# Sample-state retention spread over twice the slots, later group-norm slots, and the hand-over from the slot loop to the branch projections on the tensor engine

A Trainium2 kernel in raw Bass, reviewed for correctness before it was run.

## The reference

~~~python
import math
import jax, jax.numpy as jnp
from jax import lax
import numpy as np
D_MODEL = 2048
BATCH = 1
SEQ = 512
DEPTH = 1
DEC_BATCH = 8
DEC_SEQ = 8
PAST_LEN = 2048
PAGE_SIZE = 128
HEAD_DIM_A = 64
N_HEADS_A = D_MODEL // 128
N_KV_A = N_HEADS_A // 4
GROUP_A = N_HEADS_A // N_KV_A
WINDOW = 128
ATTN_BLOCK = 128
N_HEADS_R = 8
DK_R = D_MODEL // (4 * N_HEADS_R)
DV_R = 2 * DK_R
RET_CHUNK = 128
PEER_HEADS = 8
N_KEYS = 128
N_EXPERTS = N_KEYS * N_KEYS
PEER_TOPK = 16
D_KEY = 256
D_KEY_HALF = D_KEY // 2
PEER_BLOCK = 128
PLE_DIM = 256
ROPE_THETA = 10000.0
EPS = 1e-6
NEG_INF = -1e30
IN_SIZES = (N_HEADS_A * HEAD_DIM_A, N_KV_A * HEAD_DIM_A, N_KV_A * HEAD_DIM_A,
            N_HEADS_R * DK_R, N_HEADS_R * DK_R, N_HEADS_R * DV_R, N_HEADS_R * DV_R,
            D_MODEL, D_MODEL)
IN_COLS = sum(IN_SIZES)
kernel_name = "hybrid_swa_retention_peer_step"
def _rms_norm(x, g):
    xf = x.astype(jnp.float32)
    y = xf * lax.rsqrt(jnp.mean(xf * xf, axis=-1, keepdims=True) + EPS)
    return (y * g.astype(jnp.float32)).astype(x.dtype)
def _rope(x, pos):
    d = x.shape[-1]
    inv = ROPE_THETA ** (-jnp.arange(0, d, 2, dtype=jnp.float32) / d)
    ang = pos.astype(jnp.float32)[:, None] * inv[None, :]
    cos = jnp.cos(ang)[:, None, :]
    sin = jnp.sin(ang)[:, None, :]
    xf = x.astype(jnp.float32)
    x1, x2 = xf[..., : d // 2], xf[..., d // 2:]
    return jnp.concatenate([x1 * cos - x2 * sin, x2 * cos + x1 * sin], axis=-1).astype(x.dtype)
def _sink_window_attention(q, k, v, q_pos, k_pos, sinks):
    s = jnp.einsum('bnqkgd,bnskd->bnkgqs', q, k).astype(jnp.float32) * (q.shape[-1] ** -0.5)
    diff = q_pos[:, :, None] - k_pos[:, None, :]
    ok = (diff >= 0) & (diff <= WINDOW) & (k_pos[:, None, :] >= 0)
    s = jnp.where(ok[None, :, None, None], s, NEG_INF)
    sink = sinks.astype(jnp.float32)[None, None, :, :, None, None]
    m = jnp.maximum(s.max(axis=-1, keepdims=True), sink)
    e = jnp.exp(s - m)
    p = e / (e.sum(axis=-1, keepdims=True) + jnp.exp(sink - m))
    return jnp.einsum('bnkgqs,bnskd->bnqkgd', p.astype(v.dtype), v)
def _retention(q, k, v, s0):
    Bn, T, H, _ = q.shape
    dv = v.shape[-1]
    C = math.gcd(T, RET_CHUNK)
    NC = T // C
    log_g = jnp.log1p(-jnp.exp2(-5.0 - jnp.arange(H, dtype=jnp.float32)))
    i = jnp.arange(C, dtype=jnp.float32)
    diff = i[:, None] - i[None, :]
    intra = jnp.where(diff[None] >= 0, jnp.exp(jnp.maximum(diff, 0.0)[None] * log_g[:, None, None]), 0.0)
    cross = jnp.exp((i + 1.0)[:, None] * log_g[None, :])
    kdec = jnp.exp((C - 1.0 - i)[:, None] * log_g[None, :])
    cdec = jnp.exp(C * log_g)
    def to_chunks(a):
        return a.astype(jnp.float32).reshape(Bn, NC, C, H, a.shape[-1]).transpose(1, 0, 2, 3, 4)
    def step(s, qkv):
        qc, kc, vc = qkv
        att = jnp.einsum('bihd,bjhd->bhij', qc, kc) * intra[None]
        o = (jnp.einsum('bhij,bjhv->bihv', att, vc)
             + jnp.einsum('bihd,bhdv->bihv', qc, s) * cross[None, :, :, None])
        s = s * cdec[None, :, None, None] + jnp.einsum('bjhd,bjhv->bhdv', kc * kdec[None, :, :, None], vc)
        return s, o
    s_fin, o = lax.scan(step, s0.astype(jnp.float32), (to_chunks(q), to_chunks(k), to_chunks(v)))
    o = o.transpose(1, 0, 2, 3, 4).reshape(Bn, T, H, dv)
    return o, s_fin.astype(s0.dtype)
def _peer(h, w_query, sub_keys, u_tab, v_tab):
    T = h.shape[0]
    qry = (h @ w_query).reshape(T, PEER_HEADS, 2, D_KEY_HALF)
    sc = jnp.einsum('thpc,pnc->thpn', qry, sub_keys).astype(jnp.float32)
    top_s, top_i = lax.top_k(sc, PEER_TOPK)
    comb = (top_s[:, :, 0, :, None] + top_s[:, :, 1, None, :]).reshape(T, PEER_HEADS, PEER_TOPK * PEER_TOPK)
    cidx = (top_i[:, :, 0, :, None] * N_KEYS + top_i[:, :, 1, None, :]).reshape(T, PEER_HEADS, PEER_TOPK * PEER_TOPK)
    best_s, best_j = lax.top_k(comb, PEER_TOPK)
    eidx = jnp.take_along_axis(cidx, best_j, axis=-1)
    gate = jax.nn.softmax(best_s, axis=-1)
    nblk = -(-T // PEER_BLOCK)
    pad = nblk * PEER_BLOCK - T
    hp = jnp.pad(h, ((0, pad), (0, 0))).reshape(nblk, PEER_BLOCK, D_MODEL)
    ip = jnp.pad(eidx, ((0, pad), (0, 0), (0, 0))).reshape(nblk, PEER_BLOCK, PEER_HEADS, PEER_TOPK)
    gp = jnp.pad(gate, ((0, pad), (0, 0), (0, 0))).reshape(nblk, PEER_BLOCK, PEER_HEADS, PEER_TOPK)
    def blk(args):
        hb, ib, gb = args
        u = u_tab[ib]
        a = jnp.einsum('bd,bhkd->bhk', hb, u).astype(jnp.float32)
        a = jax.nn.gelu(a, approximate=False) * gb
        return jnp.einsum('bhk,bhkd->bd', a.astype(v_tab.dtype), v_tab[ib])
    out = lax.map(blk, (hp, ip, gp)).reshape(nblk * PEER_BLOCK, D_MODEL)[:T]
    return out.astype(h.dtype)
def _layer(x, pe, pos0, k_buf, v_buf, s0, ln1, w_in, sinks, ln_ret, w_br_a, w_br_r, w_o,
           ln2, w_query, sub_keys, peer_u, peer_v, ln_ple, w_ple_gate, w_ple_proj):
    Bn, T, _ = x.shape
    pos = pos0 + jnp.arange(T, dtype=jnp.int32)
    h = _rms_norm(x, ln1)
    offs = [sum(IN_SIZES[:j]) for j in range(1, len(IN_SIZES))]
    q_a, k_a, v_a, q_r, k_r, v_r, g_r, gate_a, gate_r = jnp.split(h @ w_in, offs, axis=-1)
    q_a = _rope(q_a.reshape(Bn, T, N_HEADS_A, HEAD_DIM_A), pos).reshape(Bn, T, N_KV_A, GROUP_A, HEAD_DIM_A)
    k_a = _rope(k_a.reshape(Bn, T, N_KV_A, HEAD_DIM_A), pos)
    v_a = v_a.reshape(Bn, T, N_KV_A, HEAD_DIM_A)
    if k_buf is None:
        NB = T // ATTN_BLOCK
        qb = q_a.reshape(Bn, NB, ATTN_BLOCK, N_KV_A, GROUP_A, HEAD_DIM_A)
        kb = k_a.reshape(Bn, NB, ATTN_BLOCK, N_KV_A, HEAD_DIM_A)
        vb = v_a.reshape(Bn, NB, ATTN_BLOCK, N_KV_A, HEAD_DIM_A)
        k_ctx = jnp.concatenate([jnp.concatenate([jnp.zeros_like(kb[:, :1]), kb[:, :-1]], axis=1), kb], axis=2)
        v_ctx = jnp.concatenate([jnp.concatenate([jnp.zeros_like(vb[:, :1]), vb[:, :-1]], axis=1), vb], axis=2)
        q_pos = pos.reshape(NB, ATTN_BLOCK)
        k_pos = q_pos[:, :1] - ATTN_BLOCK + jnp.arange(2 * ATTN_BLOCK, dtype=jnp.int32)[None, :]
        new_k, new_v = k_a[:, -WINDOW:], v_a[:, -WINDOW:]
    else:
        k_all = jnp.concatenate([k_buf.astype(k_a.dtype), k_a], axis=1)
        v_all = jnp.concatenate([v_buf.astype(v_a.dtype), v_a], axis=1)
        qb, k_ctx, v_ctx = q_a[:, None], k_all[:, None], v_all[:, None]
        q_pos = pos[None, :]
        k_pos = (pos0 - WINDOW + jnp.arange(WINDOW + T, dtype=jnp.int32))[None, :]
        new_k, new_v = k_all[:, -WINDOW:], v_all[:, -WINDOW:]
    o_a = _sink_window_attention(qb, k_ctx, v_ctx, q_pos, k_pos, sinks.reshape(N_KV_A, GROUP_A))
    br_a = o_a.reshape(Bn, T, N_HEADS_A * HEAD_DIM_A) @ w_br_a
    q_r = _rope(q_r.reshape(Bn, T, N_HEADS_R, DK_R), pos)
    k_r = _rope(k_r.reshape(Bn, T, N_HEADS_R, DK_R), pos) * (DK_R ** -0.5)
    v_r = v_r.reshape(Bn, T, N_HEADS_R, DV_R)
    o_r, s_new = _retention(q_r, k_r, v_r, s0)
    mu = o_r.mean(axis=-1, keepdims=True)
    var = jnp.mean((o_r - mu) ** 2, axis=-1, keepdims=True)
    o_r = (o_r - mu) * lax.rsqrt(var + EPS) * ln_ret.astype(jnp.float32).reshape(N_HEADS_R, DV_R)
    o_r = o_r.reshape(Bn, T, N_HEADS_R * DV_R).astype(x.dtype) * jax.nn.silu(g_r)
    br_r = o_r @ w_br_r
    x = x + (jax.nn.sigmoid(gate_a) * br_a + jax.nn.sigmoid(gate_r) * br_r) @ w_o
    h2 = _rms_norm(x, ln2)
    x = x + _peer(h2.reshape(Bn * T, D_MODEL), w_query, sub_keys, peer_u, peer_v).reshape(Bn, T, D_MODEL)
    x = x + jax.nn.sigmoid(_rms_norm(x, ln_ple) @ w_ple_gate) * (pe @ w_ple_proj)
    return x, new_k, new_v, s_new
def setup_inputs(seed: int = 0) -> dict:
    key = jax.random.key(seed)
    ks = jax.random.split(key, 24)
    f = jnp.float32
    nrm = lambda k, shape, s=1.0: jax.random.normal(k, shape, f) * s
    gain = lambda k, shape: 1.0 + 0.02 * jax.random.normal(k, shape, f)
    return {
        "x_prompt": nrm(ks[0], (BATCH, SEQ, D_MODEL)),
        "x_sample": nrm(ks[1], (DEC_BATCH, DEC_SEQ, D_MODEL)),
        "cache_k_win": nrm(ks[2], (DEPTH, DEC_BATCH, WINDOW, N_KV_A, HEAD_DIM_A)),
        "cache_v_win": nrm(ks[3], (DEPTH, DEC_BATCH, WINDOW, N_KV_A, HEAD_DIM_A)),
        "state_ret": nrm(ks[4], (DEPTH, DEC_BATCH, N_HEADS_R, DK_R, DV_R)),
        "p_prompt": nrm(ks[5], (DEPTH, BATCH, SEQ, PLE_DIM)),
        "p_sample": nrm(ks[6], (DEPTH, DEC_BATCH, DEC_SEQ, PLE_DIM)),
        "ln1": gain(ks[7], (DEPTH, D_MODEL)),
        "w_in": nrm(ks[8], (DEPTH, D_MODEL, IN_COLS), D_MODEL ** -0.5),
        "attn_sinks": nrm(ks[9], (DEPTH, N_HEADS_A), 0.5),
        "ln_ret": gain(ks[10], (DEPTH, N_HEADS_R * DV_R)),
        "w_branch_attn": nrm(ks[11], (DEPTH, N_HEADS_A * HEAD_DIM_A, D_MODEL), (N_HEADS_A * HEAD_DIM_A) ** -0.5),
        "w_branch_ret": nrm(ks[12], (DEPTH, N_HEADS_R * DV_R, D_MODEL), (N_HEADS_R * DV_R) ** -0.5),
        "w_out": nrm(ks[13], (DEPTH, D_MODEL, D_MODEL), D_MODEL ** -0.5),
        "ln2": gain(ks[14], (DEPTH, D_MODEL)),
        "w_peer_query": nrm(ks[15], (DEPTH, D_MODEL, PEER_HEADS * D_KEY), D_MODEL ** -0.5),
        "peer_sub_keys": nrm(ks[16], (DEPTH, 2, N_KEYS, D_KEY_HALF), D_KEY_HALF ** -0.5),
        "peer_u": nrm(ks[17], (DEPTH, N_EXPERTS, D_MODEL), D_MODEL ** -0.5),
        "peer_v": nrm(ks[18], (DEPTH, N_EXPERTS, D_MODEL), PEER_HEADS ** -0.5),
        "ln_ple": gain(ks[19], (DEPTH, D_MODEL)),
        "w_ple_gate": nrm(ks[20], (DEPTH, D_MODEL, D_MODEL), D_MODEL ** -0.5),
        "w_ple_proj": nrm(ks[21], (DEPTH, PLE_DIM, D_MODEL), PLE_DIM ** -0.5),
        "ln_final": gain(ks[22], (D_MODEL,)),
    }
def reference(x_prompt, x_sample, cache_k_win, cache_v_win, state_ret, p_prompt, p_sample,
              ln1, w_in, attn_sinks, ln_ret, w_branch_attn, w_branch_ret, w_out, ln2,
              w_peer_query, peer_sub_keys, peer_u, peer_v, ln_ple, w_ple_gate, w_ple_proj, ln_final):
    xp, xs = x_prompt, x_sample
    kp_l, vp_l, sp_l, ks_l, vs_l, ss_l = [], [], [], [], [], []
    for i in range(DEPTH):
        lw = (ln1[i], w_in[i], attn_sinks[i], ln_ret[i], w_branch_attn[i], w_branch_ret[i], w_out[i],
              ln2[i], w_peer_query[i], peer_sub_keys[i], peer_u[i], peer_v[i],
              ln_ple[i], w_ple_gate[i], w_ple_proj[i])
        s0 = jnp.zeros((xp.shape[0], N_HEADS_R, DK_R, DV_R), xp.dtype)
        xp, kp, vp, sp = _layer(xp, p_prompt[i], 0, None, None, s0, *lw)
        xs, kn, vn, sn = _layer(xs, p_sample[i], PAST_LEN, cache_k_win[i], cache_v_win[i], state_ret[i], *lw)
        kp_l.append(kp); vp_l.append(vp); sp_l.append(sp)
        ks_l.append(kn); vs_l.append(vn); ss_l.append(sn)
    y_prompt = _rms_norm(xp, ln_final)
    y_sample = _rms_norm(xs, ln_final)
    return (y_prompt, y_sample, jnp.stack(kp_l), jnp.stack(vp_l), jnp.stack(sp_l),
            jnp.stack(ks_l), jnp.stack(vs_l), jnp.stack(ss_l))
_drawn_inputs = setup_inputs
def setup_inputs(seed=0):
    import zlib
    import numpy as np
    out = dict(_drawn_inputs(seed))
    spreads = {}
    factors = {'attn_sinks': 31.979, 'ln_ret': 11.412, 'ln_ple': 200.0, 'ln_final': 22.543, 'ln2': 9.599}
    for name, (base, spread) in spreads.items():
        noise = np.random.default_rng([zlib.crc32(name.encode()), seed]).standard_normal(out[name].shape)
        drawn = base * np.exp(spread * noise) if base else spread * noise
        out[name] = __import__('jax').numpy.asarray(drawn.astype(out[name].dtype))
    for name, factor in factors.items():
        out[name] = (out[name] * factor).astype(out[name].dtype)
    return out
~~~

## The kernel before

This version passed the check below.

Parts that the change does not touch are left out, as marked.

~~~python
from contextlib import ExitStack, contextmanager
import numpy as np
import concourse.bass as bass
from concourse import mybir
F32 = mybir.dt.float32
F32R = mybir.dt.float32r
U32 = mybir.dt.uint32
ALU = mybir.AluOpType
ACT = mybir.ActivationFunctionType
AX = mybir.AxisListType
P = 128
D = 2048
KD = D // P
NP_TOK, NB_S, NS_S = 512, 8, 8
T = NP_TOK + NB_S * NS_S
TH = T // 2
TT = 5
ROWS = [P] * 4 + [T - 4 * P]
HA, KVA, DA = 16, 4, 64
HR, DKR, DVR = 8, 64, 128
PH, NK, TOPK = 8, 128, 16
PAST = 2048
EPS = 1e-6
QA, KA, VA, QR, KR, VR = 0, 8, 10, 12, 16, 20
N_FEAT = 28
ROPE = [*range(QA, KA + 2), *range(QR, KR + 4)]
VALUES = [VA, VA + 1, *range(VR, VR + 8)]
N_KEEP = 18
GR, GA, GB = 0, 8, 24
N_SPILL = 40
B_IN = 0
B_BR = B_IN + (N_FEAT + N_SPILL) * 2
B_O = B_BR + KD * 2
B_Q = B_O + KD * 2
B_U = B_Q + KD * 2
NCHUNK = NK
GRP = 4
NG = NCHUNK // GRP
GT = 32
NGT = T // GT
NPRE = NG
PRE = NPRE * GRP
TX = 32
TG = P + TX
GR_X = 5
NK_G = GR_X * TX
TD = T - TG
ND = TD // GT
UA = 24
UG = 4 * ND
B_PG = B_U + 2 * NCHUNK
N_BLOCKS = B_PG + 36
W_V = B_U + 2 * NCHUNK
NV = 8 * NG
SKIP = NV
A_IN, A_BR = 0, N_FEAT
A_O = A_BR + 2 * KD
A_Q = A_O + KD
A_PG = A_Q + KD
R_IN, R_U = 0, N_SPILL
R_PG = R_U + NCHUNK
SCALE = DA ** -0.5
N_H0 = 4
N_HF = 6
N_SLOT = 2 * N_SPILL
S_RET, S_SMP, S_MEAN, S_ROOT, S_PAIR = 42, 58, 62, 71, 72
def kept(f):
    return f if f < VA else KA + 2 + 2 * (f % 4) + (f >= KR)
def item(s, first, n):
    return s - first if 0 <= s - first < n else None
class Chain:
    def __init__(self, eng, sem):
        self.eng, self.sem, self.n, self.loops = eng, sem, 0, []
    def did(self, ins):
        ins.then_inc(self.sem, 1)
        self.n += 1
    def wait(self, back=0):
        v = self.n - back
        for reg, per in self.loops:
            v = reg * per + v
        self.eng.wait_ge(self.sem, v)
    @contextmanager
    def loop(self, count, per):
        with self.eng.Fori(0, count) as i:
            start = self.n
            self.loops.append((i, per))
# ... lines 87 to 97 left out
def build(nc, d, o):
    ctx = ExitStack()
    with ctx:
        base = (nc.sbuf_base + 63) // 64 * 64
        limit = base + nc.sbuf_bytes_remaining - 64
        def at(name, shape, dt, offset):
            size = 4
            for s in shape[1:]:
                size *= s
            assert offset % 4 == 0 and base + offset + size <= limit, (name, offset, size, limit - base)
            return nc.alloc_sbuf_tensor_at(name, shape, dt, offset=base + offset)
        def run(start, *items):
# ... lines 110 to 117 left out
        TB = T * 4
# ... lines 119 to 202 left out
        v_rows = nc.dram_tensor("v_rows", (NK * NK, D), F32, kind="Internal").ap()
# ... lines 204 to 214 left out
        PS = ctx.enter_context(nc.psum_tensor("PS", [P, 8, 512], F32))
        def ring_a(t):
            return PS[:, 2 * (t % 2):2 * (t % 2) + 2, 0:TH]
        def ring_f(t):
            return PS[:, 2 * t:2 * t + 2, 0:TH] if t < 4 else ring_a(t)
        def ring_b(t):
            return PS[:, 4 + 2 * (t % 2):6 + 2 * (t % 2), 0:TH]
        names = """raw0 raw1 hi lo used free_a free_b vt const ones x0 x1 x2 x3 x4 x5 x6 x7 x_again s0 s0_out gn0 gn1 gab0 gab1 gin0 gin1
# ... lines 223 to 225 left out
            rt_mm rt_at rt_qx rt_o rt_of rt_sf ro_c st_mm st_at st_kb st_o st_of st_s st_sf
            gn_h gn_mu gn_dd gn_q gn_v gn_vv gn_rt gn_rs gn_b gn_s gn_x gn_hi gn_done gsig
            tabf tabr tabn smalls ck0 ck1 cv0 cv1
            oah oab m_done sc_mm sc_f ft_x ft_e ft_g tr_g trf_g oh g_mm g_ev gat ahi a_rdy pas asp0 asp1 gl0 gl1
            v_raw0 v_raw1 v_raw2 v_raw3 v_hi v_lo v_used v_free relaid index el0 el1 row0 row1 row2 row3 row4
            a_sel axpy gx_t gx sqd ssq summed sgm xl yd""".split()
        S = {n: ctx.enter_context(nc.semaphore("s_" + n)) for n in names}
        s_raw = [S["raw0"], S["raw1"]]
# ... lines 234 to 236 left out
        def _(sp):
# ... lines 238 to 271 left out
            def values(g, loops=(), more=True):
                bl = [(r, 8 * n) for r, n in loops]
                for j in range(8):
                    if more and j == 0:
                        sp.wait_ge(S["gat"], at_step(GRP * (g + 1), [(r, GRP * n) for r, n in loops]))
                        gated_inputs(g + 2, g % 2, loops)
# ... lines 278 to 302 left out
        def _(pool):
# ... lines 304 to 340 left out
            def states(t):
                pool.dma_start(s0[t][:], d["state"][:, t]).then_inc(S["s0"], 16)
            def new_state(t):
                pool.wait_ge(S["st_sf"], 2 * t + 2)
                pool.dma_start(o["s_smp"][:, t], s0[t][:]).then_inc(S["s0_out"], 16)
            def gates(p):
                for h in (2 * p, 2 * p + 1):
                    pool.dma_start(gn_g[p % 2][:, h % 2], d["spill"][GR + h]).then_inc(S[f"gn{p % 2}"], 16)
            def oa_low(h):
                pool.wait_ge(S["oah"], h + 1)
                nc.gpsimd.tensor_tensor(oa_lo[:, h], o_a[:, h], oa_hi[:, h].bitcast(F32), ALU.subtract
                                        ).then_inc(S["oab"], 1)
            for t in range(N_SPILL):
# ... lines 354 to 360 left out
                    if b < 4:
                        keys(b + 4)
                    cached(b + 2)
                    if b < 4:
                        keys(b + 5)
                    cached(b + 3)
                if t == 19:
                    pool.wait_ge(S["bs_mm"], NB_S)
                    pool.wait_ge(S["kv_out"], 32)
                    states(0)
                    pool.dma_start(intra_s[:], d["intra_s"]).then_inc(S["tabn"], 16)
                    pool.wait_ge(S["bs_t"], NB_S)
                    states(1)
                    pool.wait_ge(S["bs_o"], NB_S)
                    states(2)
                    pool.wait_ge(S["bs_m"], NB_S)
                    states(3)
                if t == 28:
                    pool.wait_ge(S["rt_sf"], 16)
                    pool.dma_start(o["s_pr"], s_prompt[:]).then_inc(S["sp_out"], 16)
                    new_state(0)
                    new_state(1)
                if t == 29:
                    new_state(2)
                    new_state(3)
                if t == 31:
                    pool.wait_ge(S["s0_out"], 64)
                    for u in range(2):
                        pool.wait_ge(S[f"spill{u}"], 16 * 4)
                    gates(0)
                    gates(1)
                if 31 <= t < 35:
                    oa_low(2 * (t - 31))
                    oa_low(2 * (t - 31) + 1)
                if t in (35, 36):
                    pool.wait_ge(S["gn_x"], 2 * (t - 34))
                    gates(t - 33)
            for u in range(2):
                pool.wait_ge(S[f"spill{u}"], 16 * (N_SPILL // 2))
            pool.wait_ge(S["gn_rs"], 1)
            pool.wait_ge(S["gn_b"], HR)
            for u in range(2):
                for r in range(2):
                    pool.dma_start(g_ab[:, u, r], d["spill"][u + (GA if r == 0 else GB)]).then_inc(S[f"gab{u}"], 16)
            with pool.Fori(1, KD // 2) as i:
                for u in range(2):
                    pool.wait_ge(S["m_done"], i * 2 + (u - 1))
                    for r in range(2):
                        pool.dma_start(g_ab[:, u, r], d["spill"][i * 2 + (u + (GA if r == 0 else GB))]
                                       ).then_inc(S[f"gab{u}"], 16)
            pool.wait_ge(s_used, B_O)
            pool.dma_start(x[:], d["xT"]).then_inc(S["x_again"], 16)
            def split(b, loops=()):
                pool.wait_ge(s_hi, at_step(b + 1, loops))
                nc.gpsimd.tensor_tensor(wlo[:, b % 2], raw[:, b % 2], whi[:, b % 2].bitcast(F32), ALU.subtract
                                        ).then_inc(s_lo, 1)
            def put(t, loops=(), per=1, more=True):
# ... lines 418 to 482 left out
        def _(act):
# ... lines 484 to 587 left out
            def retained(n):
                c, t = n // 4, n % 4
                act.wait_ge(S["rt_o"], n + 1)
                nc.scalar.activation(o_r[:, 2 * t:2 * t + 2, c * P:(c + 1) * P], PS[:, 2:4, 0:P],
                                     ACT.Copy).then_inc(S["ro_c"], 1)
            def retained_s(t):
                act.wait_ge(S["st_o"], t + 1)
                nc.scalar.activation(o_r[:, 2 * t:2 * t + 2, NP_TOK:T], PS[:, 2, 0:P].rearrange(
# ... lines 596 to 608 left out
            def or_high(h):
                act.wait_ge(S["gn_x"], h + 1)
                nc.scalar.activation(or_hi[:, h], o_r[:, h], ACT.Copy).then_inc(S["gn_hi"], 1)
            for s in range(N_SLOT):
# ... lines 613 to 616 left out
                elif s < 32 + NB_S:
                    exps_s(s - 32)
                h = item(s, S_MEAN, HR)
                if h is not None:
                    squared(h)
                    oa_high(h)
                if s == S_ROOT:
                    act.wait_ge(S["gn_vv"], 1)
                    nc.scalar.activation(gn_root[0:HR], gn_var[0:HR], ACT.Sqrt).then_inc(S["gn_rt"], 1)
                    swish(0)
                if s and s % 2 == 0:
                    spilled(s // 2 - 1)
                if s >= 16:
                    relay(s // 2 - 8, 2 + s % 2)
                if s == 0:
                    values_turned(len(VALUES) - 1)
                elif s < 33:
                    copy_pt(s - 1)
                elif s < 33 + NB_S:
                    copy_pts(s - 33)
                n = item(s, S_RET, 16)
                if n is not None:
                    retained(n)
                t = item(s, S_SMP, 4)
                if t is not None:
                    retained_s(t)
                p = item(s, S_PAIR, HR // 2)
                if p is not None:
                    for h in (2 * p, 2 * p + 1):
                        or_high(h)
                    if p < HR // 2 - 1:
                        swish(p + 1)
            split(B_BR + 1)
            spilled(N_SPILL - 1)
            def weights(b0, n, loops=()):
                with act.Fori(0, n) as j:
                    split(b0, [*loops, (j, 2)])
                    split(b0 + 1, [*loops, (j, 2)])
            with act.Fori(0, KD // 2) as j:
                for u in range(2):
                    act.wait_ge(S[f"gab{u}"], j * 32 + 32)
                    nc.scalar.activation(g_ab[:, u], g_ab[:, u], ACT.Sigmoid).then_inc(S["gsig"], 1)
                    split(B_BR + 2 * u + 2, [(j, 4)])
                    relay(j * 2 + u, 4)
                    split(B_BR + 2 * u + 3, [(j, 4)])
            for j in range(KD):
# ... lines 663 to 761 left out
            def values(g, loops=(), more=True):
                for j in range(8):
                    if more or j < 5:
                        value_high(8 * g + j + 3, loops)
                    if more and j in (0, 2, 4, 5):
                        high(GRP * (g + 1) + (j + 1) // 2, loops, g > 0 and j == 0)
            values(0)
            with act.Fori(0, (NG - 2) // 2) as i:
# ... lines 770 to 799 left out
            def squared_and_weighed(t):
                act.wait_ge(S["pas"], t + 1)
                square(3, t)
                act.wait_ge(S["sqd"], 3 * KD + t + 1)
                nc.scalar.activation(x[:, t], x[:, t], ACT.Copy, scale=lns[:, 3, t:t + 1]).then_inc(S["xl"], 1)
            for t in range(KD):
                if 0 < t < KD - 1:
# ... lines 807 to 817 left out
        def _(dve):
# ... lines 819 to 828 left out
            def inverse_root(rstd=rstd, rms_m=rms_m, b=None):
                ch.did(v.reciprocal(rstd[:], rstd[:]))
                if b is not None:
                    split(b)
                ch.wait()
# ... lines 834 to 1017 left out
            def state(n):
# ... lines 1019 to 1021 left out
                else:
# ... lines 1023 to 1025 left out
                    dve.wait_ge(S["ro_c"], n + 1)
                    dst = o_r[:, 2 * t:2 * t + 2, c * P:(c + 1) * P]
                    v.tensor_tensor(dst, dst, PS[:, 2:4, P:2 * P], ALU.add).then_inc(S["rt_of"], 1)
            def retained_s(t):
                if t < 2:
                    dve.wait_ge(S["rt_o"], 16)
                else:
                    dve.wait_ge(S["st_o"], t - 1)
                v.tensor_tensor(qx[:, t % 2, 0:64], feat[:, kept(QR + t), NP_TOK:T], cross[:, t, P:P + 64], ALU.mult
                                ).then_inc(S["rt_qx"], 1)
                dve.wait_ge(S["st_mm"], t + 1)
                v.tensor_tensor(att[0:64, t % 2, :, 0:64], PS[0:64, 0:2, 0:64], intra_s[0:64, 2 * t:2 * t + 2],
                                ALU.mult).then_inc(S["st_at"], 1)
                if t:
                    dve.wait_ge(S["st_s"], 2 * t)
                for u in range(2):
                    h = 2 * t + u
                    v.tensor_tensor(kb[0:64, u], k_tok[0:64, 4, h].unsqueeze(1).broadcast_to([64, NB_S, DKR]),
                                    mkd[0:64, h].unsqueeze(2).broadcast_to([64, NB_S, DKR]), ALU.mult
                                    ).then_inc(S["st_kb"], 1)
            def state_s(t):
                dve.wait_ge(S["ro_c"], 16 + t + 1)
                dst = o_r[:, 2 * t:2 * t + 2, NP_TOK:T]
                v.tensor_tensor(dst, dst, PS[:, 2:4, P:P + 64], ALU.add).then_inc(S["st_of"], 1)
                for q in range(2):
                    dve.wait_ge(S["st_s"], 2 * t + q + 1)
                    st = s0[t][:, 4 * q:4 * q + 4]
                    v.scalar_tensor_tensor(st, st, cdec[:, 1, t:t + 1],
                                           PS[:, q, :].rearrange("p (b v) -> p b v", b=4),
                                           ALU.mult, ALU.add).then_inc(S["st_sf"], 1)
            def heads():
                dve.wait_ge(S["sp_out"], 16)
                dve.wait_ge(S["st_o"], 4)
                for h in range(HR):
                    v.tensor_scalar(head_h[:, h], iota[:, 0:HR], float(h), None, ALU.is_equal).then_inc(S["gn_h"], 1)
                v.tensor_copy(pick_h[:], ident[0:HR, 0:HR].unsqueeze(2).broadcast_to([HR, HR, P])
                              ).then_inc(S["gn_h"], 1)
            def centred(h):
                dve.wait_ge(S["gn_mu"], h + 1)
                v.scalar_tensor_tensor(halves(o_r[:, h]), PS[:, 0:2, 0:TH], -1.0 / DVR, halves(o_r[:, h]),
                                       ALU.mult, ALU.add).then_inc(S["gn_dd"], 1)
            def roots():
                dve.wait_ge(S["gn_v"], HR)
                dve.wait_ge(S["s0_out"], 64)
                v.tensor_scalar(halves(gn_var[0:HR]), PS[0:HR, 2:4, 0:TH], 1.0 / DVR, EPS, ALU.mult, ALU.add
# ... lines 1071 to 1080 left out
            def scaled(p):
# ... lines 1082 to 1088 left out
                for h in pair:
                    ch.wait(back=1 - h % 2)
                    v.tensor_tensor(o_r[:, h], o_r[:, h], gn_g[p % 2][:, h % 2], ALU.mult).then_inc(S["gn_x"], 1)
                for h in pair:
                    dve.wait_ge(S["gn_hi"], h + 1)
                    v.tensor_tensor(or_lo[:, h], o_r[:, h], or_hi[:, h].bitcast(F32), ALU.subtract
                                    ).then_inc(S["gn_done"], 1)
            dve.wait_ge(S["rope"], len(ROPE))
            for p in range(2):
                ch.did(v.tensor_copy(qs[:, :, p].rearrange("p b (g s) -> p g b s", g=4),
                                     feat[:, QA + 4 * p:QA + 4 * p + 4, NP_TOK:T].rearrange(
                                         "p g (b s) -> p g b s", b=NB_S)))
            dve.wait_ge(S["as_e"], 2)
            for s in range(N_SLOT):
                if s < 32:
                    a_mask(s)
                elif s < 32 + NB_S:
                    if s == 32:
                        dve.wait_ge(S["smalls"], 48)
                    b_mask(s - 32)
                n = item(s, S_RET, 16)
                if n is not None:
                    if n == 0:
                        dve.wait_ge(S["tabn"], 48)
                    retained(n)
                t = item(s, S_SMP, 4)
                if t is not None:
                    retained_s(t)
                h = item(s, S_MEAN, HR)
                if h is not None:
                    if h == 0:
                        heads()
                    centred(h)
                if s == S_ROOT:
                    roots()
                if s:
                    split(2 * N_FEAT + s + 1)
                if s < 32:
                    a_prob(s)
                elif s < 32 + NB_S:
                    b_prob(s - 32)
                if 2 <= s < 34:
                    a_out(s - 2)
                elif 34 <= s < 34 + NB_S:
                    b_out(s - 34)
                if n is not None:
                    state(n)
                if t is not None:
                    state_s(t)
                p = item(s, S_PAIR, HR // 2)
                if p is not None:
                    scaled(p)
            split(B_BR + 1)
            with ch.loop(KD // 2, 4) as i:
                for u in range(2):
                    dve.wait_ge(S["gsig"], i * 2 + (u + 1))
                    for r in range(2):
                        b = B_BR + 2 * u + r
                        split(b + 2, [(i, 4)])
                        v.tensor_tensor(halves(br_t[:, r]), ring_a(r), halves(g_ab[:, u, r]), ALU.mult
                                        ).then_inc(s_free_a, 1)
                    dve.wait_ge(s_free_a, i * 4 + (A_BR + 2 * u + 2))
                    ch.did(v.tensor_tensor(br_t[:, 2], br_t[:, 0], br_t[:, 1], ALU.add))
                    ch.wait()
                    hi_lo(br_t[:, 2], h_hi[:, i * 2 + u], h_lo[:, i * 2 + u]).then_inc(S["m_done"], 1)
                    dve.wait_ge(S["m_done"], i * 2 + (u + 1))
            dve.wait_ge(S["x_again"], 16)
            def add_output(j):
                dve.wait_ge(s_used, B_O + 2 * j + 2)
                xt = halves(x[:, j])
                v.tensor_tensor(xt, xt, ring_a(j), ALU.add).then_inc(s_free_a, 1)
            for j in range(KD - 1):
                split(B_O + 2 * j + 2)
# ... lines 1162 to 1180 left out
            def query(t, loops=()):
# ... lines 1182 to 1187 left out
                dve.wait_ge(s_used, at_step(B_Q + 2 * t + 2, bl))
                v.tensor_tensor(halves(qf[:, t % 2]), ring_a(t), halves(rstd[:]), ALU.mult).then_inc(s_free_a, 1)
            def settled():
                ch.wait()
# ... lines 1192 to 1319 left out
            def gate_out(b, n, loops=()):
                u = b % 2
                if n == 0 and b >= 2:
                    dve.wait_ge(S[f"gput{u}"], at_step(16 * (b // 2), [(r, 16) for r in loops]))
                both = PS[:, 2 * (n % 2):2 * (n % 2) + 2].rearrange("p b (q r i) -> p (b q) i r", q=2, r=2)
# ... lines 1325 to 1399 left out
            def values(g, loops=(), more=True):
                bl = [(r, 8 * n) for r, n in loops]
                fl = [(r, KD * n) for r, n in loops]
                steps = [(g, i) for i in range(GR_X if not more else GR_X - 1)]
                if g:
                    steps = [(g - 1, GR_X - 1), *steps]
                turns = (0, 0, 1, 2, 3, 4) if not more else (4, 5, 6, 7) if g == 0 else (1, 2, 3, 6, 7)
                if g:
                    dve.wait_ge(S["v_free"], at_step(KD * g, fl))
                if g:
                    picked(g, loops)
                for j in range(8):
# ... lines 1412 to 1415 left out
                    if more or j < 5:
                        value_low(8 * g + j + 3, loops)
                    if more and j in (1, 3, 5, 6):
                        low(GRP * (g + 1) + j // 2, loops)
                    if more and j in (0, 2, 4, 5):
                        product(GRP * (g + 1) + (j + 1) // 2, loops)
                    if g == 0 and j == 3:
                        picked(g, loops)
                    for turn, (round, i) in zip(turns, steps):
                        if turn == j:
                            axpy(round, i, loops)
                    if not more and j >= 5:
                        if j == 5:
                            for q in range(2):
# ... lines 1430 to 1450 left out
            def projected(n):
# ... lines 1452 to 1454 left out
                else:
                    dve.wait_ge(s_used, B_PG + q + 1)
                v.tensor_copy(halves(proj[:, n]), ring_a(n)).then_inc(s_free_a, 1)
            def low_part(k):
                dve.wait_ge(S["hhi"], 4 * KD + k + 1)
# ... lines 1460 to 1475 left out
            for n in range(KD):
                projected(n)
                if n >= 3 and n % 2 == 1:
                    low_part((n - 3) // 2)
                if n in (5, 9, 13):
# ... lines 1481 to 1487 left out
            def ple(t, loops=(), more=True):
                bl, tl = [(r, 4) for r in loops], [(r, 2) for r in loops]
                more = more and (t > 0 or loops)
                if more:
                    split(B_PG + 6 + 2 * t, bl)
# ... lines 1493 to 1507 left out
            for k in range(KD):
                dve.wait_ge(S["xl"], k + 1)
                v.tensor_tensor(x[:, k], x[:, k], rstd2[:], ALU.mult).then_inc(S["yd"], 1)
        @block.tensor
        def _(pe):
            mm = nc.tensor.matmul
            def tile(dst, w, slot_k, xh, xl, ks, first, last, at=0):
                slot, m, kt = slot_k
                wh = whi[:, slot].rearrange("p (m k) c -> p m k c", k=kt)
                wl = wlo[:, slot].rearrange("p (m k) c -> p m k c", k=kt)
                for n, k in enumerate(ks):
                    for r, (w, xx) in enumerate(((wh, xh), (wh, xl), (wl, xh))):
                        for a in range(2):
                            ins = mm(dst[:, a], w[:, m, at + n], xx[:, k, a * TH:(a + 1) * TH],
                                     start=first and n == 0 and r == 0,
                                     stop=last and n == len(ks) - 1 and r == 2)
                return ins
            def full_tile(dst, b, xh, xl, loops=(), h0=None):
                for s in range(2):
                    pe.wait_ge(s_lo, at_step(b + s + 1, loops))
                    if h0 is not None:
                        for k in range(8):
                            pe.wait_ge(S["h_done"], h0 + 8 * s + k + 1)
                            ins = tile(dst, None, ((b + s) % 2, 0, 8), xh, xl, [8 * s + k], s + k == 0,
                                       s * k == 7, at=k)
                        ins.then_inc(s_used, 1)
                        continue
                    tile(dst, None, ((b + s) % 2, 0, 8), xh, xl, range(8 * s, 8 * s + 8), s == 0, s == 1
                         ).then_inc(s_used, 1)
            def counted_tile(dst, b):
# ... lines 1538 to 1582 left out
            for t in range(N_H0 + 1, N_FEAT):
                pe.wait_ge(s_free_a, t - 1)
                pe.wait_ge(s_lo, 2 * t + 1)
                if t == N_H0 + 1:
                    for k in range(8):
                        pe.wait_ge(S["h_done"], KD + k + 1)
                        ins = tile(ring_a(t), None, (0, 0, 8), h_hi, h_lo, [k], k == 0, False, at=k)
                    ins.then_inc(s_used, 1)
                else:
                    tile(ring_a(t), None, (0, 0, 8), h_hi, h_lo, range(8), True, False).then_inc(s_used, 1)
                if KR <= t - 2 < VR:
                    keys_over(t - 2 - KR)
# ... lines 1595 to 1597 left out
                if t == N_H0 + 1:
                    for k in range(8, KD):
                        pe.wait_ge(S["h_done"], KD + k + 1)
                        ins = tile(ring_a(t), None, (1, 0, 8), h_hi, h_lo, [k], False, k == KD - 1, at=k - 8)
                    ins.then_inc(s_used, 1)
                else:
                    tile(ring_a(t), None, (1, 0, 8), h_hi, h_lo, range(8, KD), False, True).then_inc(s_used, 1)
            def a_scores(n):
                t, c = n // 4, n % 4
# ... lines 1607 to 1696 left out
            def r_out(n):
# ... lines 1698 to 1713 left out
                ins.then_inc(S["rt_o"], 1)
            def s_scores(t):
                if t:
                    pe.wait_ge(S["st_sf"], 2 * t)
# ... lines 1718 to 1723 left out
                             start=True, stop=True)
                ins.then_inc(S["st_mm"], 1)
            def s_out(t):
                pe.wait_ge(S["rt_qx"], 16 + t + 1)
                pe.wait_ge(S["s0"], 64)
                pe.wait_ge(S["st_at"], t + 1)
                pe.wait_ge(S["ro_c"], 16 + t)
                if t:
                    pe.wait_ge(S["st_of"], t)
                else:
                    pe.wait_ge(S["rt_of"], 12)
                for u in range(2):
                    r = slice(64 * u, 64 * u + 64)
                    for b in range(NB_S):
                        mm(PS[:, 2 + u, P + 8 * b:P + 8 + 8 * b], s0[t][r, b], qx[r, t % 2, 8 * b:8 * b + 8],
                           start=True, stop=True)
                for u in range(2):
                    ins = mm(PS[:, 2, 64 * u:64 * u + 64], vr_tok[0:64, 4, 2 * t + u], att[0:64, t % 2, u, 0:64],
                             start=True, stop=True)
                ins.then_inc(S["st_o"], 1)
                pe.wait_ge(S["st_kb"], 2 * t + 2)
                for q in range(2):
                    for u in range(2):
                        for b in range(4):
                            ins = mm(PS[64 * u:64 * u + 64, q, b * P:(b + 1) * P], kb[0:64, u, 4 * q + b],
                                     vr_tok[0:64, 4, 2 * t + u], start=True, stop=True)
                    ins.then_inc(S["st_s"], 1)
            def means(h):
                if h:
                    pe.wait_ge(S["gn_dd"], h)
                else:
                    pe.wait_ge(S["ro_c"], 20)
                    pe.wait_ge(S["st_of"], 4)
                    pe.wait_ge(S["st_sf"], 8)
                for a in range(2):
                    ins = mm(PS[:, a, 0:TH], ones[:], o_r[:, h, a * TH:(a + 1) * TH], start=True, stop=True)
                ins.then_inc(S["gn_mu"], 1)
            def variances(h):
                pe.wait_ge(S["gn_q"], h + 1)
                if h == 0:
                    pe.wait_ge(S["gn_h"], HR + 1)
                for a in range(2):
                    ins = mm(PS[0:HR, 2 + a, 0:TH], head_h[:, h], gn_sq[:, h % 2, a * TH:(a + 1) * TH],
                             start=h == 0, stop=h == HR - 1)
                ins.then_inc(S["gn_v"], 1)
            def spread(h):
                if h < 2:
                    pe.wait_ge(S["gn_rs"], 1)
                else:
                    pe.wait_ge(S["gn_x"], h - h % 2)
                for a in range(2):
                    ins = mm(PS[:, 2 * (h % 2) + a, 0:TH], pick_h[:, h], gn_root[0:HR, a * TH:(a + 1) * TH],
                             start=True, stop=True)
                ins.then_inc(S["gn_b"], 1)
            for s in range(N_SLOT):
                t, b = s // 2, 2 * N_FEAT + s
                if s < 32:
                    a_scores(s)
                elif s < 32 + NB_S:
                    b_scores(s - 32)
                n, e = item(s, S_RET, 16), item(s, S_SMP, 4)
                h, p = item(s, S_MEAN, HR + 1), item(s, S_PAIR, HR // 2)
                if n is not None:
                    r_scores(n)
                if e is not None:
                    s_scores(e)
                if h is not None and h < HR:
                    means(h)
                if p is not None:
                    spread(2 * p)
                    spread(2 * p + 1)
                if s == 0:
                    pe.wait_ge(S["trf_v"], 2 * len(VALUES) - 2)
                if s == 2:
                    pe.wait_ge(S["trf_k"], 8)
                if s % 2 == 0 and t >= 2:
                    pe.wait_ge(s_free_b, t - 1)
                pe.wait_ge(s_lo, b + 1)
                tile(ring_b(t), None, (s % 2, 0, 8), h_hi, h_lo, range(8 * (s % 2), 8 * (s % 2) + 4), s % 2 == 0, False)
                if s == 0:
                    values_over(VALUES[-1])
                if 1 <= s < 33:
                    a_turn(s - 1)
                elif 33 <= s < 33 + NB_S:
                    b_turn(s - 33)
                if 2 <= s < 34:
                    a_values(s - 2)
                elif 34 <= s < 34 + NB_S:
                    b_values(s - 34)
                if n is not None:
                    r_out(n)
                if e is not None:
                    s_out(e)
                if h:
                    variances(h - 1)
                tile(ring_b(t), None, (s % 2, 0, 8), h_hi, h_lo, range(8 * (s % 2) + 4, 8 * (s % 2) + 8), False,
                     s % 2 == 1, at=4).then_inc(s_used, 1)
            pe.wait_ge(S["oab"], 8)
            pe.wait_ge(S["gn_done"], HR)
            for m in range(2):
                for r, (xh, xl) in enumerate(((oa_hi, oa_lo), (or_hi, or_lo))):
                    b = B_BR + 2 * m + r
                    pe.wait_ge(s_free_a, A_BR + 2 * m + r - 1)
                    pe.wait_ge(s_lo, b + 1)
                    tile(ring_a(r), None, (r, 0, 8), xh, xl, range(8), True, True).then_inc(s_used, 1)
            with pe.Fori(2, KD) as m:
                for r, (xh, xl) in enumerate(((oa_hi, oa_lo), (or_hi, or_lo))):
                    pe.wait_ge(s_free_a, m * 2 + (A_BR + r - 1))
                    pe.wait_ge(s_lo, m * 2 + (B_BR + r + 1))
                    tile(ring_a(r), None, (r, 0, 8), xh, xl, range(8), True, True).then_inc(s_used, 1)
            pe.wait_ge(s_free_a, A_O - 1)
            for s in range(2):
                pe.wait_ge(s_lo, B_O + s + 1)
                for k in range(8):
                    pe.wait_ge(S["m_done"], 8 * s + k + 1)
                    ins = tile(ring_a(0), None, (s, 0, 8), h_hi, h_lo, [8 * s + k], s + k == 0, s * k == 7, at=k)
                ins.then_inc(s_used, 1)
            pe.wait_ge(s_free_a, A_O)
            full_tile(ring_a(1), B_O + 2, h_hi, h_lo)
            with pe.Fori(1, KD // 2 - 1) as i:
                for u in range(2):
                    pe.wait_ge(s_free_a, i * 2 + (A_O + u - 1))
                    full_tile(ring_a(u), B_O + 2 * u, h_hi, h_lo, [(i, 4)])
            pe.wait_ge(s_free_a, A_O + KD - 3)
            full_tile(ring_a(0), B_Q - 4, h_hi, h_lo)
            pe.wait_ge(s_free_a, A_O + KD - 2)
            counted_tile(ring_a(1), B_Q - 2)
            def query(t, loops=()):
                pe.wait_ge(s_free_a, at_step(A_Q + t - 1, [(r, 2) for r in loops]))
                if t == 0:
                    for s in range(2):
                        pe.wait_ge(s_lo, B_Q + s + 1)
                        for k in range(8):
                            pe.wait_ge(S["h_done"], 2 * KD + 8 * s + k + 1)
                            ins = tile(ring_a(0), None, (s, 0, 8), h_hi, h_lo, [8 * s + k], s + k == 0, s * k == 7,
                                       at=k)
                        ins.then_inc(s_used, 1)
                        if s == 0:
                            summed_squares(1, 4)
                elif t == KD - 1:
                    counted_tile(ring_a(t), B_Q + 2 * t)
                else:
                    full_tile(ring_a(t), B_Q + 2 * t, h_hi, h_lo, [(r, 4) for r in loops])
            def scores(t, loops=(), bank=6):
                l2 = [(r, 2) for r in loops]
# ... lines 1869 to 1928 left out
            def values(g, loops=()):
# ... lines 1930 to 1932 left out
                for j in range(8):
# ... lines 1934 to 1937 left out
                    for m in range(2):
# ... lines 1939 to 1943 left out
                        for k in range(GRP):
                            for r, (w, xx) in enumerate(((wh, a_hi), (wh, a_lo), (wl, a_hi))):
                                ins = mm(PS[:, f % 8, 0:TD], w[:, m, k], xx[:, par, k],
                                         start=k + r == 0, stop=k == GRP - 1 and r == 2)
                        ins.then_inc(S["v_used" if m else "vt"], 1)
            values(0)
# ... lines 1950 to 1969 left out
            for q in range(4):
                pe.wait_ge(s_lo, B_PG + q + 1)
                for m in range(4):
                    pe.wait_ge(s_free_a, A_PG + 4 * q + m - 1)
                    if q == 0 and m == 1:
                        pe.wait_ge(S["gx"], 9)
                    tile(ring_a(m), None, (q % 2, m, 2), p_hi, p_lo, range(2), True, True
                         ).then_inc(S["vt"] if m < 3 else s_used, 1)
            full_tile(ring_b(0), B_PG + 4, h_hi, h_lo, h0=4 * KD)
# ... lines 1979 to 1991 left out
def _tables():
# ... lines 1993 to 2003 left out
    t["iota"] = np.tile(np.arange(P, dtype=f), (P, 1))
    inv = (10000.0 ** (-np.arange(0, DA, 2) / DA)).astype(f)
    pos = np.concatenate([np.arange(NP_TOK), PAST + np.tile(np.arange(NS_S), NB_S)]).astype(f)
    ang = (pos[None, :] * inv[:, None]).astype(f)
    t["cos"] = np.tile(np.cos(ang), (4, 1)).astype(f)
    t["sin"] = np.tile(np.sin(ang), (4, 1)).astype(f)
# ... lines 2010 to 2024 left out
    step = np.concatenate([np.arange(P), np.tile(np.arange(NS_S), NB_S)]).astype(f) + f(1)
# ... lines 2026 to 2033 left out
def _lay(w, kt, mt):
    K, M = w.shape
    a = w.reshape(K // (P * kt), kt, P, M // (P * mt), mt, P)
    return a.transpose(3, 0, 2, 4, 1, 5).reshape(-1, P, mt * kt * P)
def kernel(**inputs):
# ... lines 2039 to 2061 left out
    arrays = dict(
# ... lines 2063 to 2065 left out
        sink_q=np.tile(sinks[heads].reshape(1, 8, 2), (P, 1, 1)), sink_r=np.repeat(sinks, 8)[:, None],
# ... lines 2067 to 2076 left out
    for n, a in arrays.items():
        d[n] = nc.dram_tensor("in_" + n, a.shape, mybir.dt.from_np(a.dtype), kind="ExternalInput").ap()
    for n, s in outs.items():
        o[n] = nc.dram_tensor("out_" + n, s, F32, kind="ExternalOutput").ap()
    d["spill"] = nc.dram_tensor("spill_scr", (N_SPILL, P, T), F32, kind="Internal").ap()
    d["asp"] = nc.dram_tensor("act_scr", (PRE, P, T), F32, kind="Internal").ap()
    d["g_scr"] = nc.dram_tensor("gate_scr", (NGT, P, NK, GT), F32, kind="Internal").ap()
# ... lines 2084 to 2097 left out
~~~

## The change

The four sample-retention steps used to do scores, outputs and the state update in one slot each. The change gives each step two slots, outputs in the even one and the state update in the odd one, so less waiting sits between two halves of a spilled projection tile. The group norm moves four slots later and the Pool queue's transfers and low-part splits move with it. At the end of the slot loop, the attention branch tile no longer waits for the group norm, and the first retention branch tile takes the normalised heads one by one as they are done.

~~~diff
--- before.py
+++ after.py
@@ -62,9 +62,9 @@
 SCALE = DA ** -0.5
 N_H0 = 4
 N_HF = 6
 N_SLOT = 2 * N_SPILL
-S_RET, S_SMP, S_MEAN, S_ROOT, S_PAIR = 42, 58, 62, 71, 72
+S_RET, S_SMP, S_MEAN, S_ROOT, S_PAIR = 42, 58, 66, 75, 76
 def kept(f):
     return f if f < VA else KA + 2 + 2 * (f % 4) + (f >= KR)
 def item(s, first, n):
     return s - first if 0 <= s - first < n else None
@@ -377,25 +377,22 @@
                     states(3)
                 if t == 28:
                     pool.wait_ge(S["rt_sf"], 16)
                     pool.dma_start(o["s_pr"], s_prompt[:]).then_inc(S["sp_out"], 16)
-                    new_state(0)
-                    new_state(1)
-                if t == 29:
-                    new_state(2)
-                    new_state(3)
-                if t == 31:
+                if 29 <= t < 33:
+                    new_state(t - 29)
+                if t == 33:
                     pool.wait_ge(S["s0_out"], 64)
                     for u in range(2):
                         pool.wait_ge(S[f"spill{u}"], 16 * 4)
                     gates(0)
                     gates(1)
-                if 31 <= t < 35:
-                    oa_low(2 * (t - 31))
-                    oa_low(2 * (t - 31) + 1)
-                if t in (35, 36):
-                    pool.wait_ge(S["gn_x"], 2 * (t - 34))
-                    gates(t - 33)
+                if 33 <= t < 37:
+                    oa_low(2 * (t - 33))
+                    oa_low(2 * (t - 33) + 1)
+                if t in (37, 38):
+                    pool.wait_ge(S["gn_x"], 2 * (t - 36))
+                    gates(t - 35)
             for u in range(2):
                 pool.wait_ge(S[f"spill{u}"], 16 * (N_SPILL // 2))
             pool.wait_ge(S["gn_rs"], 1)
             pool.wait_ge(S["gn_b"], HR)
@@ -636,11 +633,11 @@
                     copy_pts(s - 33)
                 n = item(s, S_RET, 16)
                 if n is not None:
                     retained(n)
-                t = item(s, S_SMP, 4)
-                if t is not None:
-                    retained_s(t)
+                e = item(s, S_SMP, 8)
+                if e is not None and e % 2 == 0:
+                    retained_s(e // 2)
                 p = item(s, S_PAIR, HR // 2)
                 if p is not None:
                     for h in (2 * p, 2 * p + 1):
                         or_high(h)
@@ -1042,12 +1039,13 @@
                     h = 2 * t + u
                     v.tensor_tensor(kb[0:64, u], k_tok[0:64, 4, h].unsqueeze(1).broadcast_to([64, NB_S, DKR]),
                                     mkd[0:64, h].unsqueeze(2).broadcast_to([64, NB_S, DKR]), ALU.mult
                                     ).then_inc(S["st_kb"], 1)
-            def state_s(t):
+            def output_s(t):
                 dve.wait_ge(S["ro_c"], 16 + t + 1)
                 dst = o_r[:, 2 * t:2 * t + 2, NP_TOK:T]
                 v.tensor_tensor(dst, dst, PS[:, 2:4, P:P + 64], ALU.add).then_inc(S["st_of"], 1)
+            def state_s(t):
                 for q in range(2):
                     dve.wait_ge(S["st_s"], 2 * t + q + 1)
                     st = s0[t][:, 4 * q:4 * q + 4]
                     v.scalar_tensor_tensor(st, st, cdec[:, 1, t:t + 1],
@@ -1110,11 +1108,11 @@
                 if n is not None:
                     if n == 0:
                         dve.wait_ge(S["tabn"], 48)
                     retained(n)
-                t = item(s, S_SMP, 4)
-                if t is not None:
-                    retained_s(t)
+                e = item(s, S_SMP, 8)
+                if e is not None and e % 2 == 0:
+                    retained_s(e // 2)
                 h = item(s, S_MEAN, HR)
                 if h is not None:
                     if h == 0:
                         heads()
@@ -1132,10 +1130,10 @@
                 elif 34 <= s < 34 + NB_S:
                     b_out(s - 34)
                 if n is not None:
                     state(n)
-                if t is not None:
-                    state_s(t)
+                if e is not None:
+                    (state_s if e % 2 else output_s)(e // 2)
                 p = item(s, S_PAIR, HR // 2)
                 if p is not None:
                     scaled(p)
             split(B_BR + 1)
@@ -1740,8 +1738,9 @@
                 for u in range(2):
                     ins = mm(PS[:, 2, 64 * u:64 * u + 64], vr_tok[0:64, 4, 2 * t + u], att[0:64, t % 2, u, 0:64],
                              start=True, stop=True)
                 ins.then_inc(S["st_o"], 1)
+            def s_states(t):
                 pe.wait_ge(S["st_kb"], 2 * t + 2)
                 for q in range(2):
                     for u in range(2):
                         for b in range(4):
@@ -1780,14 +1779,14 @@
                 if s < 32:
                     a_scores(s)
                 elif s < 32 + NB_S:
                     b_scores(s - 32)
-                n, e = item(s, S_RET, 16), item(s, S_SMP, 4)
+                n, e = item(s, S_RET, 16), item(s, S_SMP, 8)
                 h, p = item(s, S_MEAN, HR + 1), item(s, S_PAIR, HR // 2)
                 if n is not None:
                     r_scores(n)
-                if e is not None:
-                    s_scores(e)
+                if e is not None and e % 2 == 0:
+                    s_scores(e // 2)
                 if h is not None and h < HR:
                     means(h)
                 if p is not None:
                     spread(2 * p)
@@ -1812,21 +1811,26 @@
                     b_values(s - 34)
                 if n is not None:
                     r_out(n)
                 if e is not None:
-                    s_out(e)
+                    (s_states if e % 2 else s_out)(e // 2)
                 if h:
                     variances(h - 1)
                 tile(ring_b(t), None, (s % 2, 0, 8), h_hi, h_lo, range(8 * (s % 2) + 4, 8 * (s % 2) + 8), False,
                      s % 2 == 1, at=4).then_inc(s_used, 1)
             pe.wait_ge(S["oab"], 8)
-            pe.wait_ge(S["gn_done"], HR)
             for m in range(2):
                 for r, (xh, xl) in enumerate(((oa_hi, oa_lo), (or_hi, or_lo))):
                     b = B_BR + 2 * m + r
                     pe.wait_ge(s_free_a, A_BR + 2 * m + r - 1)
                     pe.wait_ge(s_lo, b + 1)
-                    tile(ring_a(r), None, (r, 0, 8), xh, xl, range(8), True, True).then_inc(s_used, 1)
+                    if m == 0 and r == 1:
+                        for h in range(HR):
+                            pe.wait_ge(S["gn_done"], h + 1)
+                            ins = tile(ring_a(r), None, (r, 0, 8), xh, xl, [h], h == 0, h == HR - 1, at=h)
+                    else:
+                        ins = tile(ring_a(r), None, (r, 0, 8), xh, xl, range(8), True, True)
+                    ins.then_inc(s_used, 1)
             with pe.Fori(2, KD) as m:
                 for r, (xh, xl) in enumerate(((oa_hi, oa_lo), (or_hi, or_lo))):
                     pe.wait_ge(s_free_a, m * 2 + (A_BR + r - 1))
                     pe.wait_ge(s_lo, m * 2 + (B_BR + r + 1))
~~~

## The check

The check is the build for the chip, then a run in the instruction-level simulator with its race detector on. The run must end, and the outputs must be finite and agree with the reference within bounds. The ways it can end:

A. it passes
B. a data race: two accesses to the same memory (SBUF, PSUM or DRAM) that nothing orders, a PSUM bank conflict among them
C. a semaphore race: a wait that different increments can meet, or an increment or clear that is not ordered with a wait and can change what the wait sees
D. deadlock or hang: instructions wait on each other for ever, whether the build finds the cycle, the simulator stops, or the run times out
E. NaN or inf turns up in an output or on the way
F. wrong values: finite, but they differ from the reference by more than the check allows
G. a read of memory that was never written or still holds another tile's data, or an access out of bounds
H. the build refuses the kernel: no space, an operand or instruction that the hardware rules do not allow, or a check of the builder such as low-precision accumulation
I. the chip stops the program with an error

## The review, before the run

**Branch start, the doubtful place.** The old code had `pe.wait_ge(S["gn_done"], HR)` ahead of both first branch tiles. It covered the operands `or_hi`/`or_lo`, and also the PSUM banks. `spread(h)` writes `PS[:, 2 * (h % 2) + a, 0:TH]`, so `spread(6)` fills banks 0 and 1 and `spread(7)` fills banks 2 and 3. Both are issued in slot 79 (`S_PAIR` 76, p = 3). Their reader is DVE in `scaled(3)`. The multiply itself is left out, but the two `ch.wait(back=1 - h % 2)` calls and the guard `pe.wait_ge(S["gn_x"], h - h % 2)` in `spread` show where it sits.

The m = 0, r = 0 tile writes `ring_a(0)`, which is banks 0 and 1, columns 0:TH. Its remaining waits:
- `oab` >= 8: Pool's `oa_low(7)` at t = 36, which itself waits on ACT's `oa_high`.
- `s_free_a` >= A_BR - 1 = 27: met since the feature tiles, long before `spread(6)`.
- `s_lo` >= B_BR + 1 = 137: raised by `split(2 * N_FEAT + s + 1)` at s = 79, which is `split(136)`. In DVE's slot body this comes before `scaled(p)`.

The last PE wait tied to `scaled` is `gn_x` >= 6, which covers pair 2 only. Nothing orders DVE's read of head 6's spread factor before the overwrite of banks 0 and 1 with `start=True`. One slot tile of 48 matmuls lies between, so the read may often finish first, but no semaphore says so. DVE still has the low parts of pair 2 and `split(136)` ahead of that read. It is also a PE write against a DVE read in one bank and quadrant, which the Trainium skill's PSUM page calls a collision.

The r = 1 tile is covered. It needs `s_lo` >= 138, from DVE's `split(B_BR + 1)` after the loop, hence after `scaled(3)` in DVE order. Its per-head `gn_done` waits are sound; `at=h`, `h == 0` and `h == HR - 1` give one accumulation group and one `s_used` increment.

**Sample steps.** Found safe:
- Banks 0 and 1: `s_scores(t)` waits `st_sf` 2t. `s_states(t)` follows `s_out(t)`, which waited `st_at` t+1. `state_s` waits `st_s`.
- Banks 2 and 3: `s_out(t)` waits `ro_c` 16+t and `st_of` t. ACT reads after `st_o`, DVE after `ro_c`.
- `kb`: rewritten after `st_s` 2t, read after `st_kb` 2t+2. `qx` and `att` alternate as before.
- `s0[t]`: `state_s` writes only after `st_s`, which PE raises after the reads in `s_out(t)`.
- `means(0)` at slot 66 still waits `ro_c` 20, `st_of` 4 and `st_sf` 8.

**Slot counts.** Sample steps take slots 58 to 65, means 66 to 73, the last `variances` 74, the root 75, pairs 76 to 79. `N_SLOT` is 80, so all fit.

**Pool order.** `st_sf` reaches 2, 4, 6, 8 in slots 59, 61, 63, 65. `new_state` runs at t = 29 to 32, whose spills ACT provides at slots 60, 62, 64, 66, so there is no cycle. `oa_low` and `gates` move by two tiles, matching the four slots. `gates(2)` and `gates(3)` wait `gn_x` 2 and 4 from slots 76 and 77, and `scaled(2)` and `scaled(3)` need them in slots 78 and 79.

**Reused SBUF.** `heads` still follows `state_s(3)` on DVE, and gates still wait `s0_out` 64. The hidden layout is not newly exposed there.

**Shapes and numerics.** Operands and arithmetic are unchanged. e = 0 is handled with `is not None`, and `t` is no longer used in the visible DVE and ACT slot bodies.

Least trust: the r = 0 branch tile's write to banks 0 and 1 while `scaled(3)` may still be reading them.

A 8%, B 85%, C 2%, D 2%, E 0.5%, F 1.5%, G 0.5%, H 0.3%, I 0.2%

Forecast: B.

## The result

The version failed with a data race.

~~~text
PsumBankConflict: PSUM bank conflict (core 0): PE WRITE(PS) and the earlier DVE READ(PS) both use PSUM bank 0, partitions 0-31, and nothing orders them: the earlier instruction is DVE instruction #816 and engine PE is only synchronized with DVE instructions through #815. Two engines may not access one 2048-byte PSUM bank within the same 32-partition quadrant at the same time, reads included and whether or not their bytes overlap (here partitions 0-127 on DVE and 0-127 on PE): the bank is one single-ported RAM per partition and the hardware does not arbitrate. On trn2 the NEFF runs to completion and NRT reports TRAINIUM_NC_ERROR_TYPE_PSUM_COLLISION (NRT_EXEC_COMPLETED_WITH_ERR, code 1004), a colliding read can return corrupted data and a colliding Activation or DVE write is mostly dropped; measured for every pairing of a PE write, an Activation read or write and a DVE read or write in one block, clean across quadrants and across banks. Order the two with a semaphore wait, or put them on different banks. (neuron-cc's scheduler fences such pairs, in a pass concourse does not run; Tile serializes the accesses to each PSUM bank.)
Prior Instruction I-6731 : DVE TensorScalarPtr wait:S[s_gn_b]>=7 out=[dt.float32@o_r_74_set+3456:[[4608, 128], [1, 576]]] in=[dt.float32@o_r_74_set+3456:[[4608, 128], [1, 576]], dt.float32@ln_ret_c_56_set+6:[[8, 128], [1, 1]], dt.float32@PS_set:[[4096, 128], [512, 2], [1, 288]]] op0=AluOpType.mult reverse0=False op1=AluOpType.mult reverse1=False apply_transpose=False is_tensor_scalar_addr=False is_scalar_tensor_tensor=True is_tensor_tensor_scan=False negate_second_output=False  update:S[s_chain]++1
Current Instruction I-17196 :  PE Matmult wait:S[s_lo]>=137 out=[dt.float32@PS_set:[[4096, 128], [1, 288]]] in=[dt.float32r@oa_hi_114_set:[[4608, 128], [1, 288]], dt.float32r@w_hi_50_set:[[2048, 128], [1, 128]]] start_tensor_calc=True stop_tensor_calc=False tile_size=(128, 128) tile_position=(0, 0) 
~~~

## The repair

A later version passed the same check. Against the failing version:

~~~diff
--- before.py
+++ after.py
@@ -1812,18 +1812,19 @@
                 if n is not None:
                     r_out(n)
                 if e is not None:
                     (s_states if e % 2 else s_out)(e // 2)
                 if h:
                     variances(h - 1)
                 tile(ring_b(t), None, (s % 2, 0, 8), h_hi, h_lo, range(8 * (s % 2) + 4, 8 * (s % 2) + 8), False,
                      s % 2 == 1, at=4).then_inc(s_used, 1)
             pe.wait_ge(S["oab"], 8)
+            pe.wait_ge(S["gn_x"], HR)
             for m in range(2):
                 for r, (xh, xl) in enumerate(((oa_hi, oa_lo), (or_hi, or_lo))):
                     b = B_BR + 2 * m + r
                     pe.wait_ge(s_free_a, A_BR + 2 * m + r - 1)
                     pe.wait_ge(s_lo, b + 1)
                     if m == 0 and r == 1:
                         for h in range(HR):
                             pe.wait_ge(S["gn_done"], h + 1)
                             ins = tile(ring_a(r), None, (r, 0, 8), xh, xl, [h], h == 0, h == HR - 1, at=h)
~~~

## Why

**The fault.** In slot s = 79, `spread(6)` fills PSUM banks 0 and 1. The call comes from `item(s, S_PAIR, HR // 2)`, with `S_PAIR` = 76 and p = 3. DVE reads those banks in `scaled(3)`. The named DVE instruction is that read: it waits `s_gn_b` >= 7 and takes PS at offset 0 with `[512, 2]` steps, so banks 0 and 1. It works on `o_r` at +3456 = 6 × 576, which is head 6.

The named PE instruction is the first matmul of the m = 0, r = 0 branch tile. It reads `oa_hi`, writes PS at offset 0 (`ring_a(0)`), and waits `s_lo` >= 137, which is `B_BR + 1`.

No wait of that tile lies behind the read:
- `oab` >= 8 comes from Pool's `oa_low`.
- `s_free_a` >= 27 was met in the feature phase.
- `s_lo` >= 137 is met by DVE's `split(2 * N_FEAT + s + 1)` = `split(136)` in slot 79.

In DVE's slot body that split stands before `scaled(p)`. This fits the message: PE is synchronized "through #815", and the read is #816. That #815 belongs to the split is inferred, since the bodies of `split` and part of `scaled` are left out.

**Two parts of the change are needed.** One is the removal of `pe.wait_ge(S["gn_done"], HR)`. The other is the move of `S_PAIR` from 72 to 76.

With 72, `scaled(3)` ran in DVE slot 75. DVE slot 76 then ran `split(133)`, and PE slot 77 waited `s_lo` >= 134. That wait already put PE behind the read, so removing the `gn_done` wait alone should have been safe (not run). With 76, the last pair falls in the last slot, and no slot tile follows whose `s_lo` wait could cover it.

**The repair.** `pe.wait_ge(S["gn_x"], HR)` before the branch loop is the whole repair. `gn_x` rises once per head, at the in-place multiply by `gn_g`, so 8 means that all eight multiplies are done. Head 7's multiply first passes `ch.wait(back=1 - h % 2)` with back = 0, so the chained reads of both spread factors (head 7's stands in lines left out) are complete by then.

This is a real ordering on the chip as well as in the checker. It cures the fault. It also covers `ring_a(1)`, banks 2 and 3, which `s_lo` >= 138 from `split(B_BR + 1)` should have ordered already.

The wait is weaker than the removed one. ACT's `or_high` and DVE's subtract into `or_lo` come after `gn_x` and may still overlap the r = 0 tile. The per-head `gn_done` waits stay for the operands.

`gn_x` >= 7 at this place would appear enough for the reported read, because head 6's multiply waits with back = 1 (not run).

**Not part of it.** The split of the sample step into `output_s`, `state_s`, `s_out` and `s_states`, the Pool renumbering and the per-head tile for r = 1 all stand unchanged in the version that passed.

**Not settled.** Whether the read and the write would in fact overlap in time, and what values would result, is not shown. The checker reported missing order.

## On a chip

It could do harm on a chip: the Trainium skill's PSUM page says that a TensorE write against a VectorE read in one bank and quadrant at the same time is not arbitrated, raises `PSUM_COLLISION` (status 1004) and can give the reader wrong data. The code leaves an overlap possible: if PE is held at its `s_lo` wait, the increment that releases the matmul comes just ahead of the DVE read. No run shown measures the timing.

## The review in hindsight

The review forecast B and named the very pair in the message: head 6's read in `scaled(3)` against the r = 0 branch tile's write to banks 0 and 1. The step that decided it was to list the tile's three remaining waits and place the `s_lo` one, which DVE raises in slot 79: "In DVE's slot body this comes before `scaled(p)`." A wait on an increment by the reading engine puts nothing in order with what this engine does after that increment. It also rightly cleared r = 1 through `s_lo` >= 138.

There is one real gap. The review says that the removed `gn_done` wait covered the PSUM banks, and it checks the slot move for Pool's order and for fit ("`N_SLOT` is 80, so all fit"). With `S_PAIR` = 72, PE slot 77's wait on `s_lo` >= 134 already ordered PE behind `scaled(3)` in DVE slot 75. The new slot numbers took that second cover away. The review therefore did not say that both edits are needed.

## What to carry to other kernels

When a wait is removed or weakened because its operands are now guarded elsewhere, list also the PSUM banks that the next write reuses, and find the wait that puts it behind every other engine's last access to them. A wait on a semaphore that the reading engine raises counts only if the value waited for needs an increment attached to the read itself or coming after it in that engine's order; a later one must sit on a compute instruction or a drain, or come behind a wait or drain that covers the read. When work moves to the last trips of a loop, check which later trips' waits had been ordering it by the way.
